# A change to a kernel

A Trainium2 kernel in raw Bass. Each change is traced through the code before it is run; then its result is given, and at the end why.

## The inputs

From the reference program:

~~~python
D_MODEL = 2048
BATCH = 1
SEQ = 256
DEPTH = 1
GRID_W = 64
NA_HEAD_DIM = 64
NA_WIDTH = D_MODEL // 2
NA_HEADS = NA_WIDTH // NA_HEAD_DIM
NA_WIN_ROWS = 8
NA_WIN_COLS = 16
HG_KEY_DIM = 128
HG_VAL_DIM = 128
HG_WIDTH = D_MODEL // 2
HG_HEADS = HG_WIDTH // HG_VAL_DIM
HG_KEY_WIDTH = HG_HEADS * HG_KEY_DIM
HG_CHUNK = 64
N_BRANCHES = 2
NORM_EPS = 1e-6
IN_COLS = 4 * NA_WIDTH + 3 * HG_KEY_WIDTH + 2 * HG_WIDTH + N_BRANCHES * D_MODEL
kernel_name = "hybrid_natten_hgrn2_gated_merge_encoder"
_drawn_inputs = setup_inputs
def setup_inputs(seed: int = 0) -> dict:
    key = jax.random.key(seed)
    ks = jax.random.split(key, 11)
    f32 = jnp.float32
    nrm = lambda k, s: jax.random.normal(k, s, f32)
    x = nrm(ks[0], (BATCH, SEQ, D_MODEL))
    norm_pre_w = 1.0 + 0.02 * nrm(ks[1], (DEPTH, D_MODEL))
    w_in = nrm(ks[2], (DEPTH, D_MODEL, IN_COLS)) * D_MODEL ** -0.5
    b_gate = 0.02 * nrm(ks[3], (DEPTH, N_BRANCHES * D_MODEL))
    na_rel_bias = 0.1 * nrm(ks[4], (DEPTH, NA_HEADS, 2 * NA_WIN_ROWS - 1, 2 * NA_WIN_COLS - 1))
    hg_lb_logits = 0.5 * nrm(ks[5], (DEPTH + 1, 2, HG_KEY_WIDTH))
    hg_norm_w = 1.0 + 0.02 * nrm(ks[6], (DEPTH, HG_WIDTH))
    w_branch = nrm(ks[7], (DEPTH, NA_WIDTH + HG_WIDTH, D_MODEL)) * NA_WIDTH ** -0.5
    w_out = nrm(ks[8], (DEPTH, D_MODEL, D_MODEL)) * D_MODEL ** -0.5
    norm_post_w = 1.0 + 0.02 * nrm(ks[9], (DEPTH, D_MODEL))
    return {"x": x, "norm_pre_w": norm_pre_w, "w_in": w_in, "b_gate": b_gate,
            "na_rel_bias": na_rel_bias, "hg_lb_logits": hg_lb_logits, "hg_norm_w": hg_norm_w,
            "w_branch": w_branch, "w_out": w_out, "norm_post_w": norm_post_w}
def setup_inputs(seed=0):
    import zlib
    import numpy as np
    out = dict(_drawn_inputs(seed))
    spreads = {}
    factors = {'b_gate': 8.0, 'na_rel_bias': 12.269, 'hg_norm_w': 11.446, 'norm_post_w': 11.275}
    for name, (base, spread) in spreads.items():
        noise = np.random.default_rng([zlib.crc32(name.encode()), seed]).standard_normal(out[name].shape)
        drawn = base * np.exp(spread * noise) if base else spread * noise
        out[name] = __import__('jax').numpy.asarray(drawn.astype(out[name].dtype))
    for name, factor in factors.items():
        out[name] = (out[name] * factor).astype(out[name].dtype)
    return out
~~~

## The kernel

This version passes the check below. Parts that the changes do not touch are left out, as marked.

~~~python
from contextlib import ExitStack
import concourse.bass as bass
from concourse import mybir
ALU = mybir.AluOpType
ACT = mybir.ActivationFunctionType
AX = mybir.AxisListType
F32 = mybir.dt.float32
F32R = mybir.dt.float32r
U32 = mybir.dt.uint32
P = 128
T = 256
D = 2048
KT = D // P
NG = 8
# ... lines 15 to 22 left out
EPS = 1e-6
NEG = -1e30
IN_SLOTS = 10
TAIL_GATES = (24, 25, 27, 28, 29, 30, 26, 31)
I_SLOTS = (30, 31)
TAIL = len(TAIL_GATES)
PRE_BLOCKS = 4
N_PRE = 4 * PRE_BLOCKS
M_IN = NG * IN_SLOTS + TAIL
N_IN = N_PRE + M_IN
N_BR = D // P
LAST_BLOCK = 3
RAW = 4
# ... lines 36 to 38 left out
EARLY_LEVELS, LATE_LEVELS = (0, 1, 2), (3, 4, 5, 6)
# ... lines 40 to 57 left out
    def settle(self, engine, but=0):
# ... lines 59 to 61 left out
def encoder_layer(nc, x, norm_pre_w, w_in, b_gate, band_bias, hg_lb_logits, hg_norm_w, w_branch,
                  w_out, norm_post_w, out):
# ... lines 64 to 66 left out
    with ExitStack() as ctx:
# ... lines 68 to 72 left out
        branch_hl = sb("branch_hl", [P, 2 * NG, 2 * T], F32R)
# ... lines 74 to 78 left out
        x_tok = big[:, 0:16, :].rearrange("p (t a) c -> p t (a c)", t=2)
        o_tok = big[:, 16:32, :].rearrange("p (t a) c -> p t (a c)", t=2)
# ... lines 81 to 109 left out
        ssq = small2[:, 32:40]
        ssum, msq, rstd = small2[:, 40:42], small2[:, 42:44], small2[:, 44:46]
# ... lines 112 to 115 left out
        post_w = wide[:, :, :].rearrange("p a b -> p (a b)")
        psum = ctx.enter_context(nc.psum_tensor("psum", [P, 8, 512], F32))
        bank = [psum[:, i, :] for i in range(8)]
        ps_scores = psum[:, 0:2, 0:2 * BAND]
        ps_o, ps_tr = bank[2:4]
        ps_proj, ps_lvl = bank[4:6], bank[6:8]
# ... lines 122 to 128 left out
        turn_bank = (None, *bank[1:4], bank[7], bank[0], bank[6], bank[1])
        first_turned = (bank[0], bank[6])
        ps_norm, ps_vec = bank[4][:, 0:KT], bank[7][:, 0:72]
# ... lines 132 to 142 left out
        half_used = sem("half_used")
        part_ready = sem("part_ready")
        tile_out = sem("tile_out")
# ... lines 146 to 164 left out
        pv_done, nz_tanh = sem("pv_done"), sem("nz_tanh")
# ... lines 166 to 168 left out
        dec_ready, lvl_done, lvl_taken = sem("dec_ready"), sem("lvl_done"), sem("lvl_taken")
# ... lines 170 to 176 left out
        tail_landed, block_sq, out_taken = sem("tail_landed"), sem("block_sq"), sem("out_taken")
        fin_step, msq2_ready, rstd2_ready = sem("fin_step"), sem("msq2_ready"), sem("rstd2_ready")
# ... lines 179 to 184 left out
        def grid_rows(ap, t):
            return ap[0].rearrange("(r u c) d -> u c r d", r=ROWS, u=2)[t]
        def store(engine, t, c):
            engine.dma_start(grid_rows(out, t)[:, :, c * 512:(c + 1) * 512],
                             o_tok[:, t, c * 512:(c + 1) * 512]).then_inc(out_stored, 16)
# ... lines 190 to 197 left out
            return n, n % RAW, raw_count(n // RAW, n % RAW)
        def token_tiles(home, c, t):
            first = big[:, 12 * c + home, t * P:(t + 1) * P]
            return bass.AP(first.tensor, first.offset, [list(first.ap[0]), [3 * T, 4], [1, P]])
        def by_columns(ap):
            return ap.rearrange("p (c r) -> p r c", r=ROWS)
        def by_rows(ap):
            return ap.rearrange("p (r c) -> p r c", r=ROWS)
        def turned_square(r, j):
            before, behind = r == 0 and j == 0, r == 2 and j == 3
            u0, halves = (1, 1) if before else (0, 1 if behind else 2)
            key_square = (j + r - 1) % 4
            src = prob[SQ * j:SQ * (j + 1), 0:SQ]
            src = bass.AP(src.tensor, src.offset + u0 * BAND + r * SQ,
                          [list(src.ap[0]), [2 * BAND, 2], [BAND, halves], [1, SQ]])
            kt, column = (0, 4) if before else (1, 0) if behind else (0, j)
# ... lines 214 to 219 stand in the diff
            return ap[:, bass.ds(i, 1)].rearrange("p a b -> p (a b)")
        def block_columns(ap, c):
            return ap[:, 512 * c:512 * (c + 1)] if isinstance(c, int) else ap[:, bass.ds(c * 512, 512)]
        def column(ap, i):
            return ap[:, i:i + 1] if isinstance(i, int) else ap[:, bass.ds(i, 1)]
        def both_tiles(ap):
            return bass.AP(ap.tensor, ap.offset, [list(ap.ap[0]), [3 * P, 2], [1, P]])
        blk = ctx.enter_context(nc.Block())
        @blk.sync
        def _(sp):
            def load(r, src, n):
                wait(sp, lo_ready, n * 2 - 2 * RAW + 2)
                dst = raw[:, r, :]
                k = src.shape[1]
                sp.dma_start(dst.rearrange("p (k c) -> p k c", k=k), src).then_inc(raw_landed[r], 16)
            def load_bias(g):
# ... lines 236 to 256 left out
            def load_x(first_k, last_k, t, landed):
                cols = slice(first_k * P, last_k * P)
                sp.dma_start(x_tok[:, t, cols], grid_rows(x, t)[:, :, cols]).then_inc(landed, 16)
            def early(n):
# ... lines 261 to 280 left out
            early(2)
            for t in range(2):
                sp.wait_ge(x_landed[1][t], 16)
            for n in range(3, N_PRE):
                early(n)
            for g in range(NG):
                group(g)
            for t in range(TAIL):
                col = GATE_TILE + TAIL_GATES[t]
                n, r, _ = place(NG, t)
                load(r, w_in_v[:, :, col * P:col * P + P], n)
            for jj in range(0, N_BR // RAW):
                for r in range(RAW):
                    load(r, w_branch_v[:, :, bass.ds(jj * (RAW * P) + r * P, P)], jj * RAW + (N_IN + r))
            for c in range(0, 4):
                for r in range(4):
                    load(r, w_out_v[:, 4 * r:4 * r + 4, bass.ds(c * 512, 512)], c * RAW + (N_IN + N_BR + r))
# ... lines 298 to 302 left out
        def _(pool):
# ... lines 304 to 322 left out
            nc.gpsimd.tensor_tensor(rstd, msq, neg_half.to_broadcast([P, 2]), ALU.pow).then_inc(rstd_ready, 1)
# ... lines 324 to 327 left out
                nc.gpsimd.memset(hg[:, 2:4, :], 1.0).then_inc(ones_set, 1)
            def power(g):
                pool.wait_ge(ms_ready, g + 1)
                nc.gpsimd.tensor_tensor(hg_rst, hg_ms, neg_half.to_broadcast([P, 2]), ALU.pow).then_inc(rst_ready, 1)
            set_ones(0)
            for g in range(1, NG):
                set_ones(g)
                power(g - 1)
            power(NG - 1)
            def out_power(t):
                pool.wait_ge(msq2_ready, t + 1)
                nc.gpsimd.tensor_tensor(rstd[:, t:t + 1], msq[:, t:t + 1], neg_half, ALU.pow).then_inc(rstd2_ready, 1)
            def add_scaled(i):
                t, c = SHARED_BLOCKS[i]
                pool.wait_ge(scaled, i + 1)
                v = block_columns(o_tok[:, t, :], c)
# ... lines 344 to 351 stand in the diff
            def split_hi(n, r, landed, h):
                if isinstance(n, int) and n == 1:
                    for k in range(2):
                        act.wait_ge(first_landed[FIRST_K + 2 * h + k], 16)
                elif h == 0:
                    act.wait_ge(raw_landed[r], landed)
                wait(act, half_used, n * 2 + h - HALVES + 1)
                nc.scalar.activation(w_hi[:, (2 * r + h) % HALVES, :], raw[:, r, 1024 * h:1024 * (h + 1)],
                                     ACT.Copy).then_inc(hi_ready, 1)
            def split_tile(n, r, landed):
                split_hi(n, r, landed, 0)
                split_hi(n, r, landed, 1)
            def split_next(n, n4, r):
                r1, c1 = (r + 1) % RAW, n4 + (r + 1) // RAW
                split_tile(n + 1, r1, raw_count(c1, r1))
            def take_part(n, b):
                act.wait_ge(half_used, n * 2 + 2)
                nc.scalar.activation(part[:, b, :], ps_proj[b][:, T:2 * T], ACT.Copy).then_inc(part_ready, 1)
            def gate_tanh(i, g, s):
                act.wait_ge(tile_out, made(g, s))
                v = at(gates, i)
                nc.scalar.activation(v, v, ACT.Tanh, scale=0.5, bias=column(half_bg, i)).then_inc(gate_ready, 1)
            def tanh_half(v, g, s, semaphore):
                act.wait_ge(tile_out, made(g, s))
                nc.scalar.activation(v[0], v[1], ACT.Tanh, scale=0.5).then_inc(semaphore, 1)
            def exp_heads(g):
                act.wait_ge(max_ready, g + 1)
                for i in range(4):
                    v = prob[:, i * BAND:(i + 1) * BAND]
                    nc.scalar.activation(v, v, ACT.Exp, bias=nmax[:, i:i + 1],
                                         accum_out=rsum[:, i:i + 1]).then_inc(exp_ready, 1)
# ... lines 383 to 395 left out
                    gate_tanh(g * 3 + 2, g, NSLOT_G2)
            def out_square(g):
                act.wait_ge(hg_out, g + 1)
                for i in range(2):
                    nc.scalar.activation(o_sq[:, i * P:(i + 1) * P], ps_tr[:, i * P:(i + 1) * P], ACT.Square,
                                         accum_out=hg_ss[:, i:i + 1]).then_inc(ss_done, 1)
            def out_scale(g):
                act.wait_ge(rst_ready, g + 1)
                for i in range(2):
                    nc.scalar.activation(o_h[:, i * P:(i + 1) * P], ps_tr[:, i * P:(i + 1) * P], ACT.Copy,
                                         scale=hg_rst[:, i:i + 1]).then_inc(o_scaled, 1)
            def hgrn_hi(g):
                act.wait_ge(ob_ready, g + 1)
                nc.scalar.activation(at(branch_hl, g + NG)[:, 0:T], o_h, ACT.Copy).then_inc(ob_hi, 1)
            def previous(g, s):
                if s == 0:
# ... lines 412 to 420 stand in the diff
            def group(g, first):
                for s in range(IN_SLOTS):
                    split_tile(*place(g, s + 1))
                    if first and s == 0:
                        take_block(PRE_BLOCKS - 1)
                    if not first:
                        previous(g, s)
                    attention(g, s)
                    take_part(place(g, s)[0], s % 2)
            def first_split_hi(k):
                act.wait_ge(first_landed[k], 16)
                nc.scalar.activation(w_hi[:, k // 2, 512 * (k % 2):512 * (k % 2) + 512],
                                     raw[:, 0, 512 * k:512 * (k + 1)],
                                     ACT.Copy).then_inc(hi_ready if k % 2 else first_w_hi, 1)
            def first_hi(t):
                act.wait_ge(xt_done, t + 1)
                for k in range(2):
                    nc.scalar.activation(x_hl[:, k, t * P:(t + 1) * P], first_turned[t][:, k * P:(k + 1) * P], ACT.Copy,
                                         scale=norm_w[:, k:k + 1]).then_inc(xhi_ready, 1)
            def x_hi(k):
                act.wait_ge(xt_done, k // 2 + 2)
                nc.scalar.activation(x_hl[:, k, 0:T], turn_bank[k // 2][:, (k % 2) * T:(k % 2 + 1) * T], ACT.Copy,
                                     scale=norm_w[:, k:k + 1]).then_inc(xhi_ready, 1)
            def square(side):
                wait(act, ss_ready, 2 * side)
                for t in range(2):
# ... lines 447 to 449 left out
                    nc.scalar.activation(squares[t], x_tok[:, t, side * (D // 2):(side + 1) * (D // 2)], ACT.Square,
                                         accum_out=ssq[:, 2 * side + t:2 * side + t + 1]).then_inc(ss_ready, 1)
            def take_block(c):
                act.wait_ge(half_used, 8 * (c + 1))
                if c == 0:
                    act.wait_ge(rstd_ready, 1)
                for t in range(2):
                    src = bank[4 + 2 * (c % 2) + t].rearrange("p (g c) -> p g c", g=4)
                    nc.scalar.activation(token_tiles(V_HOME if c < 2 else I_HOME, c % 2, t), src, ACT.Copy,
                                         scale=rstd[:, t:t + 1]).then_inc(block_taken, 1)
            def act_hi(i):
                act.wait_ge(xs_ready, i + 1)
                nc.scalar.activation(act_hl[:, 2 * i:2 * i + 2, 0:T], x_pair[i % 2], ACT.Copy).then_inc(act_hi_ready, 1)
# ... lines 463 to 469 left out
            nc.scalar.activation(norm_w, ps_norm, ACT.Copy).then_inc(norm_ready, 1)
# ... lines 471 to 483 left out
            nc.scalar.activation(vec[:, 0:72], ps_vec, ACT.Copy).then_inc(vec_ready, 1)
# ... lines 485 to 492 left out
            for n in range(2, N_PRE):
                split_tile(*early_place(n + 1))
                if n % 4 == 0:
                    take_block(n // 4 - 1)
                if n == 5:
                    act.wait_ge(lbm_ready, 1)
                    nc.scalar.activation(lb0, lb0, ACT.Exp)
                    nc.scalar.activation(lb1, lb1, ACT.Exp).then_inc(lbe_ready, 1)
                if 7 <= n < 15:
                    act_hi(n - 7)
            for g in range(NG):
                group(g, g == 0)
            for t in range(TAIL):
                split_tile(*place(NG, t + 1))
                if t > 0:
# ... lines 508 to 515 stand in the diff
                nc.scalar.activation(part[:, 0, :], ps_proj[b][:, T:2 * T], ACT.Copy).then_inc(part_ready, 1)
                act.wait_ge(half_used, n * 2 + 2)
                nc.scalar.activation(part[:, 1, :], ps_lvl[b][:, T:2 * T], ACT.Copy).then_inc(part_ready, 1)
            def split_y(j, b):
# ... lines 520 to 530 stand in the diff
            for jj in range(1, N_BR // RAW):
                for r in range(RAW):
                    n = jj * RAW + (N_IN + r)
                    split_next(n, jj + N_IN // RAW, r)
# ... lines 535 to 549 stand in the diff
            for r in range(RAW - 1):
                split_next(LAST_BLOCK * RAW + N_IN + N_BR + r, LAST_BLOCK + (N_IN + N_BR) // RAW, r)
# ... lines 552 to 565 stand in the diff
                store(act, t, c)
        @blk.vector
        def _(dve):
            take_s = Steps(take_step, LEVELS - 2)
            na_s, hg_s, ob_s = Steps(na_step, 3), Steps(hg_step, 2 * 2 + 1 + 2 * (LEVELS - 1)), Steps(ob_step, 1)
            def split_lo(n, r, h):
                dve.wait_ge(hi_ready, n * 2 + h + 1)
                i = (2 * r + h) % HALVES
                nc.vector.tensor_tensor(w_lo[:, i, :], raw[:, r, 1024 * h:1024 * (h + 1)],
                                        w_hi[:, i, :].bitcast(F32), ALU.subtract).then_inc(lo_ready, 1)
            def split_tile(n, r):
                split_lo(n, r, 0)
                split_lo(n, r, 1)
            def split_next(n, r):
                split_tile(n + 1, (r + 1) % RAW)
            def take_tile(g, s, dst):
# ... lines 582 to 584 left out
                if dst is f_in or dst is suf_b or dst is hq:
                    dst, src, prt = by_rows(dst), by_columns(src), by_columns(prt)
                nc.vector.tensor_tensor(dst, src, prt, ALU.add).then_inc(tile_out, 1)
            def scores_and_max(g, near):
                dve.wait_ge(s_done, g + 1)
                if near:
                    take_s.resume(g - 1)
                    dve.wait_ge(lvl_taken, g * 3 - 2)
                dve.wait_ge(bias_landed, (g + 1) * 16)
                nc.vector.scalar_tensor_tensor(out=prob.rearrange("p (a k) -> p a k", a=2), in0=ps_scores,
                                               scalar=HEAD ** -0.5, in1=bias[:, :, :],
                                               op0=ALU.mult, op1=ALU.add).then_inc(s_taken, 1)
# ... lines 597 to 600 left out
                nc.vector.tensor_reduce(nmax, prob.rearrange("p (i k) -> p i k", i=4), AX.X, ALU.max,
# ... lines 602 to 604 left out
            def normalise(g, near):
# ... lines 606 to 615 left out
                na_s.done(nc.vector.tensor_tensor(v, v, each, ALU.mult))
# ... lines 617 to 626 left out
            def gate_constants(v, keep, key, semaphore, g, direction):
                dve.wait_ge(semaphore, g + 1)
                i = g + 8 * direction
                hg_s.done(nc.vector.tensor_scalar(key, v, column(half_shut, i), column(half_open, i),
                                                  ALU.mult, ALU.add))
                hg_s.done(nc.vector.tensor_scalar(keep, v, column(half_open, i), column(mid, i), ALU.mult, ALU.add))
            def sides(left, right, half, left_at=0, right_at=None, spread=1):
                start = left.offset + left_at
                step = right.offset + (half if right_at is None else right_at) - start
                return bass.AP(left.tensor, start, [list(left.ap[0]), [2 * half, T // (2 * half)], [step, 2], [spread, half]])
            def grow(half, taken=None):
                if taken is not None:
                    take_s.settle(dve)
                hg_s.done(nc.vector.tensor_tensor(sides(suf_f, pre_b, half), sides(suf_f, pre_b, half),
                                                  sides(pre_f, suf_b, half, 2 * half - 1, 0, 0), ALU.mult))
                if taken is not None:
                    take_near(taken)
                hg_s.settle(dve)
                hg_s.done(nc.vector.tensor_tensor(sides(suf_b, pre_f, half), sides(suf_b, pre_f, half),
                                                  sides(suf_b, pre_f, half, half, half - 1, 0), ALU.mult))
            def decayed(g, level, taken=None):
# ... lines 648 to 654 left out
                nc.vector.tensor_tensor(sides(q_out, q_out, half), sides(hq, hq, half), sides(suf_b, pre_f, half), ALU.mult)
                nc.vector.tensor_tensor(sides(k_out, k_out, half), sides(key_f, key_b, half),
                                        sides(suf_f, pre_b, half), ALU.mult).then_inc(dec_ready, 1)
# ... lines 658 to 662 left out
            def take_near(level):
# ... lines 664 to 670 left out
                if level == last:
                    ins.then_inc(lvl_taken, 1)
                else:
                    take_s.done(ins)
            def last_near():
                dve.wait_ge(lvl_done, NG * 3 - 1)
                dve.wait_ge(lvl_taken, NG * 3 - 2)
# ... lines 678 to 683 left out
            def take_far(g):
                dve.wait_ge(lvl_done, g * 3 + 3)
                nc.vector.tensor_copy(scores_t[:, P:3 * P], ps_tr[:, 0:T]).then_inc(lvl_taken, 1)
            def attention(g, s, first=False):
# ... lines 688 to 699 left out
                if s == 6:
# ... lines 701 to 704 left out
                    hg_s.done(nc.vector.tensor_tensor(key_s, key_f, key_b, ALU.add))
                    dve.wait_ge(tile_out, made(g, NSLOT_HQ))
# ... lines 707 to 712 left out
                if s == 9:
# ... lines 714 to 716 left out
                    na_s.done(nc.vector.scalar_tensor_tensor(out=na_th, in0=na_th, scalar=1.0, in1=na_z,
                                                             op0=ALU.add, op1=ALU.mult))
                    take_near(0)
                    dve.wait_ge(pv_done, g + 1)
                    take_s.settle(dve)
                    na_s.settle(dve)
                    nc.vector.scalar_tensor_tensor(out=na_th, in0=na_th, scalar=0.5, in1=ps_o[:, 0:T], op0=ALU.mult,
                                                   op1=ALU.mult).then_inc(oa_ready, 1)
# ... lines 725 to 729 left out
            def mean_square(g):
                dve.wait_ge(ss_done, g * 2 + 2)
                nc.vector.tensor_scalar(hg_ms, hg_ss, 1.0 / P, EPS, ALU.mult, ALU.add).then_inc(ms_ready, 1)
            def hgrn_out(g):
                ob_s.begin(g)
                dve.wait_ge(hz_tanh, g + 1)
                ob_s.done(nc.vector.scalar_tensor_tensor(out=hth, in0=hth, scalar=1.0, in1=hz, op0=ALU.add,
                                                         op1=ALU.mult))
                ob_s.settle(dve)
                ob_s.end()
                dve.wait_ge(o_turned, g + 1)
                nc.vector.scalar_tensor_tensor(out=o_h, in0=ps_tr[:, T:2 * T], scalar=column(half_hgw, g), in1=hth,
                                               op0=ALU.mult, op1=ALU.mult).then_inc(ob_ready, 1)
            def hgrn_lo(g):
                dve.wait_ge(ob_hi, g + 1)
                nc.vector.tensor_tensor(at(branch_hl, g + NG)[:, T:2 * T], o_h,
                                        at(branch_hl, g + NG)[:, 0:T].bitcast(F32), ALU.subtract).then_inc(ob_lo, 1)
            def previous(g, s):
                if s == 0:
                    hg_s.resume(g - 1)
                    take_s.resume(g - 1)
                    decayed(g - 1, 3, 2)
                    decayed(g - 1, 4)
                if s == 1:
                    decayed(g - 1, 5)
                    decayed(g - 1, 6)
                    attention_lo(g - 1)
                if s == 2:
                    decayed(g - 1, 7)
                    hg_s.end()
                if s == 8:
                    hgrn_out(g - 1)
                if s == 9:
                    hgrn_lo(g - 1)
# ... lines 764 to 769 left out
            def gate_set_up():
# ... lines 771 to 774 left out
                nc.vector.tensor_scalar(half_bg, vec[:, 32:64], 0.5, None, ALU.mult)
                nc.vector.tensor_scalar(half_hgw, vec[:, 64:72], 0.5, None, ALU.mult).then_inc(vec_ready, 1)
                dve.wait_ge(lbe_ready, 1)
                link(nc.vector.tensor_tensor(lb_r, lb0, lb1, ALU.add))
                link(nc.vector.reciprocal(lb_r, lb_r))
                link(nc.vector.tensor_tensor(lb0, lb0, lb_r, ALU.mult))
                link(nc.vector.tensor_tensor(lb1, lb1, lb_r, ALU.mult))
                link(nc.vector.tensor_scalar(half_open, lb1, 0.5, None, ALU.mult))
                nc.vector.tensor_scalar(half_shut, lb1, -0.5, None, ALU.mult)
                link(nc.vector.tensor_tensor(mid, lb0, half_open, ALU.add))
            def level_masks():
                dve.wait_ge(const_step, 2 + 14)
                for level in range(1, 7):
# ... lines 788 to 790 left out
                    else:
                        ins = nc.vector.tensor_scalar(same, same, -1.0, 1.0, ALU.mult, ALU.add)
# ... lines 793 to 795 left out
            def group(g, first):
                for s in range(IN_SLOTS):
                    split_tile(*place(g, s + 1)[0:2])
                    if not first:
                        previous(g, s)
# ... lines 801 to 804 left out
            def first_lo(t):
                dve.wait_ge(xhi_ready, 2 * t + 2)
                for k in range(2):
                    nc.vector.scalar_tensor_tensor(out=x_hl[:, k, T + t * P:T + (t + 1) * P],
# ... lines 809 to 811 left out
                                                   op0=ALU.mult, op1=ALU.subtract).then_inc(xn_ready, 1)
            def x_lo(k):
                dve.wait_ge(xhi_ready, k - k % 2 + 4)
                nc.vector.scalar_tensor_tensor(out=x_hl[:, k, T:2 * T],
                                               in0=turn_bank[k // 2][:, (k % 2) * T:(k % 2 + 1) * T],
                                               scalar=norm_w[:, k:k + 1], in1=x_hl[:, k, 0:T].bitcast(F32),
                                               op0=ALU.mult, op1=ALU.subtract).then_inc(xn_ready, 1)
            def rstd_set_up():
                dve.wait_ge(ss_ready, 4)
                link(nc.vector.tensor_tensor(ssum, ssq[:, 0:2], ssq[:, 2:4], ALU.add))
                nc.vector.tensor_scalar(msq, ssum, 1.0 / D, EPS, ALU.mult, ALU.add).then_inc(msq_ready, 1)
            def make_turner():
                dve.wait_ge(rstd_ready, 1)
                dve.wait_ge(const_step, 5)
                for t in range(2):
                    nc.vector.tensor_scalar(turner[:, t, :], block[:, 0, :], rstd[:, t:t + 1], None,
                                            ALU.mult).then_inc(turner_ready, 1)
            def scale_pair(i):
# ... lines 830 to 832 left out
                nc.vector.tensor_tensor(v, x_hl[:, 2 * i:2 * i + 2, 0:T].bitcast(F32),
                                        x_hl[:, 2 * i:2 * i + 2, T:2 * T].bitcast(F32), ALU.add).then_inc(xs_step, 1)
                dve.wait_ge(xs_step, i + 1)
                nc.vector.tensor_tensor(v, v, rows, ALU.mult).then_inc(xs_ready, 1)
# ... lines 837 to 866 left out
                    rstd_set_up()
                if n == 3:
                    level_masks()
                if n == 4:
                    make_turner()
                if n == 5:
                    gate_set_up()
                    dve.wait_ge(rows_ready, 1)
                if 7 <= n < 15:
                    act_lo(n - 7)
                if 6 <= n < 14:
                    scale_pair(n - 6)
            for g in range(NG):
                group(g, g == 0)
            for t in range(TAIL):
                split_tile(*place(NG, t + 1)[0:2])
# ... lines 883 to 894 stand in the diff
                ya, yb = hz, hth
                for i, (y, ps) in enumerate(((ya, ps_proj[b]), (yb, ps_lvl[b]))):
                    dve.wait_ge(part_ready, j * 2 + (M_IN + i + 1))
                    nc.vector.tensor_tensor(y, ps[:, 0:T], part[:, i, :], ALU.add).then_inc(y_step, 1)
                for i, y in enumerate((ya, yb)):
                    dve.wait_ge(y_step, j * 4 + i + 1)
                    nc.vector.scalar_tensor_tensor(out=y, in0=at(gates, j + N_BR * i), scalar=1.0, in1=y,
                                                   op0=ALU.add, op1=ALU.mult).then_inc(y_step, 1)
                dve.wait_ge(y_step, j * 4 + 4)
                nc.vector.tensor_tensor(y_sums[b], ya, yb, ALU.add).then_inc(y_sum, 1)
            def split_y(j, b):
                dve.wait_ge(y_hi, j + 1)
                nc.vector.scalar_tensor_tensor(out=at(act_hl, j)[:, T:2 * T], in0=y_sums[b], scalar=0.5,
                                               in1=at(act_hl, j)[:, 0:T].bitcast(F32), op0=ALU.mult,
                                               op1=ALU.subtract).then_inc(y_ready, 1)
            for r in range(RAW):
                split_next(N_IN + r, r)
# ... lines 912 to 914 left out
            for jj in range(1, N_BR // RAW):
                for r in range(RAW):
                    split_next(jj * RAW + (N_IN + r), r)
                    split_y(jj * RAW + (r - 1), (r - 1) % 2)
                    merge(r % 2, jj * RAW + r)
            split_y(N_BR - 1, 1)
            def weigh(c, t):
                dve.wait_ge(block_sq, c * 2 + t + 1)
                nc.vector.tensor_tensor(at(psum, c * 2 + t), at(psum, c * 2 + t),
                                        block_columns(post_w, c), ALU.mult).then_inc(out_taken, 1)
            for c in range(0, LAST_BLOCK):
                for r in range(RAW):
                    split_next(c * RAW + (N_IN + N_BR + r), r)
                dve.wait_ge(tail_landed, 3 * 16)
                for t in range(2):
# ... lines 930 to 954 stand in the diff
                    dve.wait_ge(out_taken, 8)
                add_residual(1, c)
        @blk.tensor
        def _(pe):
            def project(n, r, sums, operand, between):
                def half(h):
                    return (2 * r + h) % HALVES, [(8 * h + kk, slice(kk * P, (kk + 1) * P)) for kk in range(8)]
                whole = sums[0] is sums[1]
                for h in range(2):
                    pe.wait_ge(hi_ready, n * 2 + h + 1)
                    if h == 1 and not whole:
                        between()
                    i, blocks = half(h)
                    for k, w in blocks:
                        nc.tensor.matmul(sums[h][:, :], w_hi[:, i, w], operand[:, k, :], start=k == 0 if whole else k % 8 == 0,
# ... lines 970 to 972 left out
                for h in range(2):
# ... lines 974 to 978 left out
                    ins.then_inc(half_used, 1)
# ... lines 980 to 984 left out
            def turn_x(first_k, last_k, t, landed):
                pe.wait_ge(landed, 16)
                for k in range(first_k, last_k):
                    ins = nc.tensor.transpose(turned(k, t), x_tok[:, t, k * P:(k + 1) * P], block[:, 0, :])
# ... lines 989 to 993 left out
            def first_products(k, t):
# ... lines 995 to 998 left out
                nc.tensor.matmul(bank[4 + t], hi, w_hi[:, k // 2, w], start=(k == 0), stop=False)
                nc.tensor.matmul(bank[4 + t], lo, w_hi[:, k // 2, w], start=False, stop=False)
                pe.wait_ge(lo_ready if k % 2 else first_w_lo, k // 2 + 1)
                return nc.tensor.matmul(bank[4 + t], hi, w_lo[:, k // 2, w], start=False, stop=False)
            def first_tile():
# ... lines 1004 to 1009 left out
                ins.then_inc(half_used, 1)
# ... lines 1011 to 1015 left out
                ins.then_inc(half_used, 1)
            def early_tile(n):
                c, r = n // 4, n % 4
                for h in range(2):
# ... lines 1020 to 1031 left out
                    elif c > 1 and r == 0 and h == 0:
# ... lines 1033 to 1035 left out
                    for t in range(2):
                        sums = bank[4 + 2 * (c % 2) + t]
# ... lines 1038 to 1044 left out
                    ins.then_inc(half_used, 1)
            def both_scores(g):
                pe.wait_ge(tile_out, made(g, NSLOT_K))
# ... lines 1048 to 1058 left out
            def heads_out(g):
# ... lines 1060 to 1071 left out
                ins.then_inc(pv_done, 1)
# ... lines 1073 to 1082 left out
            def near_session(g, levels):
                early = levels is EARLY_LEVELS
                pe.wait_ge(dec_ready, g * 8 + levels[-1] + 1)
                if early:
                    wait(pe, lvl_taken, g * 3 - 1)
                    near_scores(near_slot[0], key_s, hq, 0)
                else:
                    pe.wait_ge(lvl_taken, g * 3 + 1)
                for i, level in enumerate(levels):
                    q, k = dec_of(level)
                    ins = near_scores(near_slot[i + early], k, q, level)
# ... lines 1094 to 1103 left out
            def hgrn_sum(g):
                pe.wait_ge(lvl_taken, g * 3 + 3)
# ... lines 1106 to 1113 left out
                ins.then_inc(hg_out, 1)
            def turn_out(g):
                pe.wait_ge(o_scaled, g * 2 + 2)
                for i in range(2):
                    c = slice(i * P, (i + 1) * P)
                    ins = nc.tensor.matmul(by_columns(ps_tr[:, T:2 * T])[:, 2 * i:2 * i + 2, :], o_h[:, c],
                                           block[:, 0, :].rearrange("p (r c) -> p r c", r=2), start=True, stop=True,
                                           is_transpose=True)
                ins.then_inc(o_turned, 1)
            def attention(g, s):
                if s == 2:
                    both_scores(g)
                if s == 8:
                    heads_out(g)
                    near_session(g, EARLY_LEVELS)
            def previous(g, s):
# ... lines 1130 to 1138 stand in the diff
                    n, r, _ = place(g, s)
                    wait(pe, tile_out, made(g, s - 2))
                    def between():
                        if s == 0:
                            if not first:
                                attention(g - 1, IN_SLOTS - 1)
                        else:
                            attention(g, s - 1)
                            if not first:
                                previous(g, s - 1)
                    project(n, r, [ps_proj[s % 2]] * 2, act_hl, between)
            pe.wait_ge(const_step, 1)
            warm(WARM_UP)
            pe.wait_ge(const_step, 4)
            pe.wait_ge(norm_landed, 16)
            nc.tensor.transpose(ps_norm, norm_rows[:, :], block[0:KT, 0, 0:KT]).then_inc(norm_turned, 1)
            warm(1)
            first_tile()
            pe.wait_ge(vec_landed, 3 * 16)
            nc.tensor.transpose(ps_vec, vec_rows[:, :], block[0:72, 0, 0:72]).then_inc(vec_turned, 1)
            for n in range(1, N_PRE):
                early_tile(n)
            pe.wait_ge(act_ready, KT // 2)
            pe.wait_ge(block_taken, 2 * (PRE_BLOCKS - 1))
            for g in range(NG):
                group(g, g == 0)
            for t in range(TAIL):
                n, r, _ = place(NG, t)
# ... lines 1167 to 1173 stand in the diff
                else:
                    pe.wait_ge(y_sum, j - 1)
                project(n, r, [ps_proj[r % 2], ps_lvl[r % 2]], branch_hl, lambda: pe.wait_ge(ob_lo, NG))
            pe.wait_ge(oa_lo, NG)
            for r in range(RAW):
                branch(N_IN + r, r, r)
            for jj in range(1, N_BR // RAW):
                for r in range(RAW):
                    branch(jj * RAW + (N_IN + r), r, jj * RAW + r)
            def out_sums(c, t, r, h):
                for kk in range(2):
                    k = 4 * r + 2 * h + kk
                    w, i = slice(kk * 512, (kk + 1) * 512), (2 * r + h) % HALVES
                    hi, lo = act_hl[:, k, t * P:(t + 1) * P], act_hl[:, k, T + t * P:T + (t + 1) * P]
                    o = at(psum, c * 2 + t)
                    nc.tensor.matmul(o, hi, w_hi[:, i, w], start=(k == 0), stop=False)
                    nc.tensor.matmul(o, hi, w_lo[:, i, w], start=False, stop=False)
                    ins = nc.tensor.matmul(o, lo, w_hi[:, i, w], start=False, stop=(k == KT - 1))
                return ins
            def column_block(c):
                for r in range(RAW):
# ... lines 1195 to 1211 stand in the diff
    k = q // SQ * SQ - SQ + np.arange(BAND)
    q_col, q_row, k_col, k_row = q // ROWS, q % ROWS, k // ROWS, k % ROWS
    first = np.clip(q_col - WIN_C // 2, 0, GRID_W - WIN_C)
    seen = (k_col >= first) & (k_col < first + WIN_C)
    value = rel_bias[0][:, k_row - q_row + 7, np.where(seen, k_col - q_col + WIN_C - 1, 0)]
    return np.where(seen, value, np.float32(NEG)).reshape(NG, 2, P, 2 * BAND).transpose(0, 2, 1, 3).reshape(NG, P, 4 * BAND)
_INS = ["x", "norm_pre_w", "w_in", "b_gate", "band_bias", "hg_lb_logits", "hg_norm_w", "w_branch", "w_out",
        "norm_post_w"]
def kernel(**inputs):
    import numpy as _np
    import concourse.bacc as _bacc
    from concourse.bass_utils import run_bass_kernel_spmd as _run
    inputs["band_bias"] = banded(inputs.pop("na_rel_bias"))
    nc = _bacc.Bacc("TRN2", target_bir_lowering=False, num_devices=1)
    arrays, args = {}, []
    for name in _INS:
# ... lines 1228 to 1230 left out
    out = nc.dram_tensor("out_0", (1, T, D), F32, kind="ExternalOutput").ap()
# ... lines 1232 to 1234 left out
~~~

## The check

Each version is built for the chip and then run in the instruction-level simulator with its race detector on. The run must end, and the outputs must be finite and agree with the reference within bounds. A version can fail by a data race, a semaphore race, a deadlock, NaN or inf, wrong values, a read of memory that it has not written, or a refusal by the build. The simulator fills memory that was never written with NaN and refuses most reads of bytes that still belong to an earlier tile. The race detector takes semaphore waits and drains, with what follows from them, as order. Queue order serves between TensorE's matmuls and transposes, except in the row-tile case below; on another engine it does not order a compute instruction's write after an earlier compute instruction's read, whatever the distance. It also counts as data races, when nothing orders them, two engines on one PSUM bank and 32-partition quadrant, reads included; two matmuls from different row tiles of one tiling mode into one bank and quadrant; and two Pool instructions in which different Q7 cores both read or both write the same 16 partitions, the cores being counted from each operand's start partition. A wait on an engine's compute instruction covers its earlier compute instructions. Most reads of SBUF or PSUM bytes last written under another tensor's name are refused, padding included.

## Change 1, to the kernel above

~~~diff
--- before.py
+++ after.py
@@ -214,6 +214,10 @@
             dst = prob_t[SQ * key_square:SQ * (key_square + 1), 0, kt, SQ * column:SQ * (column + 1)]
             dst = bass.AP(dst.tensor, dst.offset, [list(dst.ap[0]), [2 * SEEN, 2], [SEEN + SQ, halves], [1, SQ]])
             return dst, src
+        def block_used(c, t):
+            if c == LAST_BLOCK:
+                return 2 * (N_IN + N_BR + RAW * LAST_BLOCK + RAW // 2) + t + 1
+            return 2 * (N_IN + N_BR + RAW * (c + 1))
         def at(ap, i):
             if isinstance(i, int):
                 return ap[:, i]
@@ -344,8 +348,8 @@
                 nc.gpsimd.tensor_tensor(v, v, block_columns(x_tok[:, t, :], c), ALU.add).then_inc(pool_out_ready, 1)
             out_power(0)
             add_scaled(0)
+            add_scaled(1)
             out_power(1)
-            add_scaled(1)
             add_scaled(2)
         @blk.scalar
         def _(act):
@@ -412,9 +416,9 @@
                     tanh_half((hth, hz), g - 1, NSLOT_HZ, hz_tanh)
                     act.wait_ge(oa_ready, g)
                     nc.scalar.activation(at(branch_hl, g - 1)[:, 0:T], na_th, ACT.Copy).then_inc(oa_hi, 1)
-                if s == 6:
+                if s == (5 if g == NG else 6):
                     out_square(g - 1)
-                if s == 7:
+                if s == (6 if g == NG else 7):
                     out_scale(g - 1)
                 if s == 9:
                     hgrn_hi(g - 1)
@@ -508,8 +512,8 @@
                     gate_tanh(TAIL_GATES[t - 1], NG, t - 1)
                 previous(NG, t)
                 take_part(place(NG, t)[0], t % 2)
+            hgrn_hi(NG - 1)
             gate_tanh(TAIL_GATES[-1], NG, TAIL - 1)
-            hgrn_hi(NG - 1)
             def take_branch(n, b, j):
                 act.wait_ge(half_used, n * 2 + 1)
                 wait(act, y_sum, j)
@@ -520,11 +524,12 @@
                 act.wait_ge(y_sum, j + 1)
                 nc.scalar.activation(at(act_hl, j)[:, 0:T], y_sums[b], ACT.Copy,
                                      scale=0.5).then_inc(y_hi, 1)
-            act.wait_ge(tile_out, M_IN)
-            act.wait_ge(pv_done, NG)
-            act.dma_start(post_w, norm_post_w.partition_broadcast(P)).then_inc(tail_landed, 16)
             for r in range(RAW):
                 split_next(N_IN + r, N_IN // RAW, r)
+                if r == 1:
+                    act.wait_ge(pv_done, NG)
+                    act.wait_ge(lvl_taken, 3 * NG)
+                    act.dma_start(post_w, norm_post_w.partition_broadcast(P)).then_inc(tail_landed, 16)
                 if r:
                     split_y(r - 1, (r - 1) % 2)
                 take_branch(N_IN + r, r % 2, r)
@@ -535,15 +540,16 @@
                     split_y(jj * RAW + (r - 1), (r - 1) % 2)
                     take_branch(n, r % 2, jj * RAW + r)
             split_y(N_BR - 1, 1)
-            for t in range(2):
-                act.dma_start(x_tok[:, t, :], grid_rows(x, t)).then_inc(tail_landed, 16)
-            def block_square(c, t, early=0):
-                act.wait_ge(half_used, c * (2 * RAW) + (2 * (N_IN + N_BR + RAW) - early))
+            def block_square(c, t):
+                act.wait_ge(half_used, block_used(c, t))
                 nc.scalar.activation(hg[:, 2 * t:2 * t + 2, :].rearrange("p a b -> p (a b)"), at(psum, c * 2 + t),
-                                     ACT.Square, accum_out=column(ssq, c + 4 * t)).then_inc(block_sq, 1)
+                                     ACT.Square, scale=D ** -0.5,
+                                     accum_out=column(ssq, c + 4 * t)).then_inc(block_sq, 1)
             for c in range(0, LAST_BLOCK):
                 for r in range(RAW):
                     split_next(c * RAW + (N_IN + N_BR + r), c + (N_IN + N_BR) // RAW, r)
+                    if c == 0 and 0 < r < 3:
+                        act.dma_start(x_tok[:, r - 1, :], grid_rows(x, r - 1)).then_inc(tail_landed, 16)
                 for t in range(2):
                     block_square(c, t)
                 act.wait_ge(block_sq, c * 2 + 2)
@@ -552,14 +558,14 @@
             def scale(i):
                 t, c = SHARED_BLOCKS[i]
                 act.wait_ge(rstd2_ready, t + 1)
-                nc.scalar.activation(block_columns(o_tok[:, t, :], c), bank[c * 2 + t], ACT.Copy,
+                v = block_columns(o_tok[:, t, :], c)
+                nc.scalar.activation(v, v if c == LAST_BLOCK else bank[c * 2 + t], ACT.Copy,
                                      scale=rstd[:, t:t + 1]).then_inc(scaled, 1)
-            block_square(LAST_BLOCK, 0, early=1)
-            act.wait_ge(out_taken, 6)
+            block_square(LAST_BLOCK, 0)
+            act.wait_ge(out_taken, 7)
             scale(0)
+            scale(1)
             block_square(LAST_BLOCK, 1)
-            act.wait_ge(out_taken, 7)
-            scale(1)
             scale(2)
             for i, (t, c) in enumerate(SHARED_BLOCKS):
                 act.wait_ge(pool_out_ready, i + 1)
@@ -883,12 +889,12 @@
                 previous(NG, t)
                 if t == 3:
                     last_near()
-                if t == 4:
                     take_far(NG - 1)
-                if t == 6:
+                if t == 5:
                     mean_square(NG - 1)
+                if t == 7:
+                    hgrn_out(NG - 1)
                 take_tile(NG, t, gates[:, TAIL_GATES[t], :])
-            hgrn_out(NG - 1)
             hgrn_lo(NG - 1)
             dve.wait_ge(gate_ready, 4 * NG)
             def merge(b, j):
@@ -930,25 +936,33 @@
                     weigh(c, t)
             for r in range(RAW - 1):
                 split_next(LAST_BLOCK * RAW + N_IN + N_BR + r, r)
+            def weigh_last(t):
+                dve.wait_ge(block_sq, 2 * LAST_BLOCK + t + 1)
+                nc.vector.tensor_tensor(block_columns(o_tok[:, t, :], LAST_BLOCK), bank[2 * LAST_BLOCK + t],
+                                        block_columns(post_w, LAST_BLOCK), ALU.mult).then_inc(out_taken, 1)
             def out_mean_square(t):
                 dve.wait_ge(block_sq, 2 * LAST_BLOCK + t + 1)
-                nc.vector.tensor_reduce(ssum[:, t:t + 1], ssq[:, 4 * t:4 * t + 4], AX.X, ALU.add).then_inc(fin_step, 1)
-                dve.wait_ge(fin_step, t + 1)
-                nc.vector.tensor_scalar(msq[:, t:t + 1], ssum[:, t:t + 1], 1.0 / D, EPS, ALU.mult,
+                nc.vector.tensor_tensor(msq[:, t:t + 1], ssum[:, t:t + 1], ssq[:, 4 * t + 3:4 * t + 4],
                                         ALU.add).then_inc(msq2_ready, 1)
             def add_residual(t, c):
-                nc.vector.scalar_tensor_tensor(out=block_columns(o_tok[:, t, :], c), in0=bank[c * 2 + t],
+                v = block_columns(o_tok[:, t, :], c)
+                nc.vector.scalar_tensor_tensor(out=v, in0=v if c == LAST_BLOCK else bank[c * 2 + t],
                                                scalar=rstd[:, t:t + 1],
                                                in1=block_columns(x_tok[:, t, :], c), op0=ALU.mult,
                                                op1=ALU.add).then_inc(out_ready, 1)
+            for t in range(2):
+                nc.vector.tensor_reduce(msq[:, t:t + 1], ssq[:, 4 * t:4 * t + 3], AX.X, ALU.add).then_inc(fin_step, 1)
+            dve.wait_ge(fin_step, 2)
+            nc.vector.tensor_scalar(ssum, msq, EPS, None, ALU.add).then_inc(fin_step, 1)
+            dve.wait_ge(fin_step, 3)
             out_mean_square(0)
-            weigh(LAST_BLOCK, 0)
+            weigh_last(0)
             dve.wait_ge(rstd2_ready, 1)
             dve.wait_ge(out_taken, 6)
             for c in (0, 1):
                 add_residual(0, c)
             out_mean_square(1)
-            weigh(LAST_BLOCK, 1)
+            weigh_last(1)
             dve.wait_ge(rstd2_ready, 2)
             for c in (0, 1, 3):
                 if c == 3:
@@ -1130,9 +1144,9 @@
                 if s == 2:
                     near_session(g - 1, LATE_LEVELS)
                     far_scores(g - 1)
-                if s == 5:
+                if s == (4 if g == NG else 5):
                     hgrn_sum(g - 1)
-                if s == 7:
+                if s == (6 if g == NG else 7):
                     turn_out(g - 1)
             def group(g, first):
                 for s in range(IN_SLOTS):
@@ -1167,7 +1181,6 @@
                 pe.wait_ge(tile_out, made(NG, t - 2))
                 project(n, r, [ps_proj[t % 2]] * 2, act_hl,
                         lambda: previous(NG, t - 1) if t else attention(NG - 1, IN_SLOTS - 1))
-            previous(NG, TAIL - 1)
             def branch(n, r, j):
                 if isinstance(j, int) and j < 2:
                     pe.wait_ge(tile_out, M_IN - 1 + j)
@@ -1195,17 +1208,20 @@
                     for h in range(2):
                         pe.wait_ge(lo_ready, c * (2 * RAW) + (2 * (N_IN + N_BR + r) + h + 1))
                         pe.wait_ge(y_ready, 4 * r + 2 * h + 2)
-                        if not (c is LAST_BLOCK and r == RAW - 1):
+                        if not (c is LAST_BLOCK and r >= RAW // 2):
                             for t in range(2):
                                 ins = out_sums(c, t, r, h)
                             ins.then_inc(half_used, 1)
+                        elif c is LAST_BLOCK:
+                            ins = out_sums(c, 0, r, h)
+                return ins
             for c in range(0, LAST_BLOCK):
                 column_block(c)
-            column_block(LAST_BLOCK)
-            for t in range(2):
+            column_block(LAST_BLOCK).then_inc(half_used, 1)
+            for r in range(RAW // 2, RAW):
                 for h in range(2):
-                    ins = out_sums(LAST_BLOCK, t, RAW - 1, h)
-                ins.then_inc(half_used, 1)
+                    ins = out_sums(LAST_BLOCK, 1, r, h)
+            ins.then_inc(half_used, 1)
 def banded(rel_bias):
     import numpy as np
     q = np.arange(T).reshape(2, P).T[:, :, None]
~~~

### Trace

1. Hunks in order.
 - `block_used(c, t)`: new `half_used` thresholds.
 - Pool: `add_scaled(1)` now comes before `out_power(1)`.
 - ACT `previous`: for g == NG, `out_square` at s=5 and `out_scale` at s=6.
 - ACT tail: `hgrn_hi(NG-1)` before the last `gate_tanh`; the `post_w` DMA moves into branch r=1 with other waits; the `x_tok` DMAs move into c=0, r=1,2; `Square` gets `scale=D ** -0.5`.
 - ACT end: `scale(1)` before `block_square(3,1)`; block 3 is scaled in place in `o_tok`.
 - DVE tail: `take_far` at t=3, `mean_square` at t=5, `hgrn_out` at t=7.
 - DVE end: `weigh_last` writes `o_tok`; the mean square is split into partial sums.
 - PE: `hgrn_sum` at 4 and `turn_out` at 6 for g == NG; `previous(NG, 7)` removed; the last block finishes r=2,3 for t=0, then for t=1.

2. Constants: M_IN=88, N_IN=104, N_BR=16. `block_used(0,t)`=2*124=248, as before. `block_used(3,t)`=2*134+t+1, so 269 and 270. On PE, tiles up to 133 give 2*134=268. `column_block(3)` skips the increment for r=2,3 and returns the last t=0 matmul, whose increment makes 269; the final t=1 matmul makes 270. The counts agree.

3. Does any wait need more than PE now gives? `split_hi` waits for `n*2 + h - HALVES + 1`. The value of HALVES is in left-out lines. Slots `(2 * r + h) % HALVES` must repeat with period 8, and the modulo would be idle at 8, so 4 or 2. At 4, tile 135 waits for 267 and 268, both reached by tile 133. At 2, tile 135 would wait for 269, which PE gives only after reading tile 135: a cycle. The size 2 would also stop ACT splitting a tile ahead of the matmuls, against the pipeline's shape, and the hold of exactly two tiles (RAW // 2) matches 4. Not proved by a printed line, but strongly indicated.

4. Does t=1 read weights still present? Tiles 134 and 135 fill four halves and nothing is split afterwards. The lo and y waits for every half are taken in `column_block`; the lo wait covers hi, since DVE's `split_lo` waits for `hi_ready` first. Bank 7 accumulates k=0..7, then 8..15, with start only at k=0. Meanwhile ACT and DVE read bank 6: another bank, so no collision.

5. Tail, t=3. DVE runs `last_near` (waits `lvl_done` 23), then `take_far(7)` (`lvl_done` 24). PE emits those in `previous(8,2)`, between the halves of tile 3. Tile 3 starts on `tile_out` made(8,1) and its split from t=2, so it needs nothing from DVE after `take_far`. Should `far_scores` need `last_near`, DVE issues that first. ACT's `take_part` waits only on PE. No cycle.

6. Tail, t=5. PE's `hgrn_sum(7)` waits for `lvl_taken` 24, given at DVE t=3. ACT `out_square` at t=5 waits for `hg_out` 8, DVE `mean_square` at t=5 waits for `ss_done` 16, Pool's power follows, and ACT `out_scale` runs at t=6. ACT's `gate_tanh` at t=5 needs take 4, and at t=6 take 5, after DVE's `mean_square`; PE's tile 6 needs only take 4. The chain moves forward. Does an early `hgrn_sum` meet overwritten gate rows? It reads earlier than before relative to the gate writes, which is safer.

7. Tail, t=7. PE's tile 7 needs take 5, then `turn_out` waits for `o_scaled` 16 from ACT t=6. DVE `hgrn_out(7)` waits for `o_turned` 8, then take 7. `turn_out` writes bank 3 after ACT has read it; tiles 6 and 7 write banks 4 and 5. `o_h` is overwritten after `o_turned`. `turn_out` is now reached as `previous(NG, TAIL - 2)` inside tile 7, so the removed call `previous(NG, 7)` has nothing left to do. ACT `hgrn_hi(7)` waits for `ob_ready` 8, which DVE gives before take 7 and without ACT's last gate. No cycle.

8. The `post_w` DMA drops `tile_out` 88. Does another order replace it? It comes after `take_branch(104)`, which waits for `half_used` 209. Tile 104 is not whole, so PE called `between`, waiting for `ob_lo` 8 before its second half and before the increments. `ob_lo` 8 comes from DVE after take 7. So the DMA follows all DVE tail work, plus `pv_done` 8 and `lvl_taken` 24. Merges already ran beside the old DMA, and this one only starts later.

9. The `x_tok` DMAs still follow `split_y(N_BR - 1, 1)`, which waits for `y_sum` 16, so all merge reads are finished. r=1 and 2 load t=0 and 1. Three transfers give 48, and DVE waits for `3 * 16` before the first `weigh`. The Trainium skill's DMA page warns that partial values of a shared count say nothing; only the complete total is awaited.

10. Mean square. Each square sum is already divided by D. DVE has passed `block_sq` 6 through `weigh(2,1)`. The reduces take columns 4t..4t+2, `fin_step` 2 orders the EPS add, and `fin_step` 3 orders its read before `msq` is rewritten. Then `block_sq` 7 or 8 precedes adding column 4t+3. The result is sum/D + EPS, as required. Pool's first read of `msq` is ordered by `rstd_ready`.

11. `weigh_last(0)` waits for `block_sq` 7, hence 269: PE and ACT are both finished with bank 6. It writes `o_tok[:, 0, 1536:2048]` and makes `out_taken` 7. All readers of the old contents of `big` precede `y_sum` 16, through later ACT splits that DVE waited for. ACT waits for `out_taken` 7 before both scales, so its in-place read finds the product. DVE (1,3) waits for `out_taken` 8. The operands are fp32 in SBUF, legal for both engines.

12. `SHARED_BLOCKS` is not printed. DVE handles (0,0),(0,1),(1,0),(1,1),(1,3), leaving (0,2),(0,3),(1,2). The old wait for `out_taken` 7 directly before `scale(1)` points to (0,3) there. Then ACT `scale(1)` needs only `rstd2_ready` 1, Pool's `add_scaled(1)` gets `scaled` 2, and `out_power(1)` follows `block_square(3,1)`. If (1,2) stood second there would be a cycle, but the old wait placement speaks against it. DVE reads banks 0 and 2 while ACT reads 4, then 7: disjoint. `weigh_last(1)` reads bank 7 after `block_sq` 8.

13. No fault is found on the printed lines. The riskiest new access is the in-place scaling of the `o_tok` block written by `weigh_last(0)`, closed by `act.wait_ge(out_taken, 7)`. The remaining doubt is a deadlock if HALVES or the order of `SHARED_BLOCKS` is other than inferred. A pass is the forecast.

Verdict before the run: it passes the check (chance of passing: 86 in 100).

### Result

The version passed the check. It also gave the right result on a Trainium2 chip.

## Why change 1 passed

A near version failed with a data race:

~~~text
PsumBankConflict: PSUM bank conflict (core 0): Activation READ(psum) and the earlier DVE READ(psum) both use PSUM bank 6, partitions 0-31, and nothing orders them: the earlier instruction is DVE instruction #1072 and engine Activation is only synchronized with DVE instructions through #1068.
Prior Instruction I-3934 : DVE TensorTensor wait:S[half_used]>=269 out=[dt.float32@big_set+5632:[[8192, 128], [1, 512]]] in=[dt.float32@psum_set+3072:[[4096, 128], [1, 512]], dt.float32@wide_set+1536:[[2048, 128], [1, 512]]] op=AluOpType.mult  update:S[out_taken]++1
[cut]
~~~

From that version to this one:

~~~diff
--- before.py
+++ after.py
@@ -938,5 +938,5 @@
                 split_next(LAST_BLOCK * RAW + N_IN + N_BR + r, r)
             def weigh_last(t):
-                dve.wait_ge(half_used, block_used(LAST_BLOCK, t))
+                dve.wait_ge(block_sq, 2 * LAST_BLOCK + t + 1)
                 nc.vector.tensor_tensor(block_columns(o_tok[:, t, :], LAST_BLOCK), bank[2 * LAST_BLOCK + t],
                                         block_columns(post_w, LAST_BLOCK), ALU.mult).then_inc(out_taken, 1)
@@ -955,13 +955,13 @@
             dve.wait_ge(fin_step, 2)
             nc.vector.tensor_scalar(ssum, msq, EPS, None, ALU.add).then_inc(fin_step, 1)
-            weigh_last(0)
             dve.wait_ge(fin_step, 3)
             out_mean_square(0)
+            weigh_last(0)
             dve.wait_ge(rstd2_ready, 1)
             dve.wait_ge(out_taken, 6)
             for c in (0, 1):
                 add_residual(0, c)
+            out_mean_square(1)
             weigh_last(1)
-            out_mean_square(1)
             dve.wait_ge(rstd2_ready, 2)
             for c in (0, 1, 3):
~~~

The easiest place to break is PSUM bank 6, the last block's t=0 sum. Two engines read it after `half_used` 269: ACT in `block_square(LAST_BLOCK, 0)` and DVE in `weigh_last(0)`. `dve.wait_ge(block_sq, 2 * LAST_BLOCK + t + 1)` asks for 7, which ACT's square itself increments, so DVE reads only after ACT's read is complete, and PE's matmuls are behind that. For t=1, the same line asks for 8 before bank 7 is read.

The near version had `dve.wait_ge(half_used, block_used(LAST_BLOCK, t))` and called `weigh_last(0)` before `out_mean_square(0)`. I-3934 shows this: `wait:S[half_used]>=269`, input `psum_set+3072` (6 × 512, bank 6), output `big_set+5632`. The unordered partner is an Activation read of bank 6, likely the `Square`. The checker's rule, also on the Trainium skill's PSUM page, is that two engines on one bank and quadrant must be ordered, reads included.

Bank 7 is being filled by PE meanwhile, a different bank. The in-place scaling on ACT is kept by `act.wait_ge(out_taken, 7)`. The mean square agrees with the old one: `scale=D ** -0.5` squares to 1/D, and `EPS` is added once, before `fin_step` 3.

The trace in hindsight. The forecast was right. Step 11 decided it: `block_sq` 7 stands behind both PE's 269 and ACT's square, so bank 6 has one reader at a time. Step 13 named the in-place scaling as riskiest; the near run's failure lay at the bank 6 read that step 11 had already closed.

One detail is off. Step 5 puts `previous(8,2)` "between the halves of tile 3", but the printed call to `between()` is guarded by `not whole`, and the tail tiles are whole. Their call stands in left-out lines of `project`. The conclusion of step 5, that there is no cycle, is borne out by the pass. Recounted: 268, 269 and 270 on `half_used`; 267 and 268 for tile 135 with HALVES at 4; `fin_step` 2 and 3; `out_taken` 7 and 8.

Step 3 guessed HALVES, and step 12 inferred the order of `SHARED_BLOCKS`; both values are left out. The pass settles that neither leads to the feared cycle.

To carry over. When a change lets a second engine read a PSUM bank that another engine also reads, check that its wait is on the other reader's completion and not merely on the matmul's semaphore that both share.
